# A change to a kernel

A Trainium2 kernel in Tile. Each change is traced through the code before it is run; then its result is given, and at the end why.

## The inputs

From the reference program:

~~~python
D_MODEL = 1024
BATCH = 1
SEQ = 256
DEPTH = 1
CHUNK = 64
MIX_WIDTH = D_MODEL
RET_WIDTH = MIX_WIDTH // 2
RWKV_WIDTH = MIX_WIDTH - RET_WIDTH
RET_HEADS = 4
RET_HEAD_DIM = RET_WIDTH // RET_HEADS
RWKV_HEAD_DIM = 64
RWKV_HEADS = RWKV_WIDTH // RWKV_HEAD_DIM
DECAY_LORA = 64
AAA_LORA = 64
GATE_LORA = 128
RWKV_COLS = 3 * RWKV_WIDTH + DECAY_LORA + AAA_LORA + GATE_LORA
IN_COLS = 4 * RET_WIDTH + RWKV_COLS
N_GROUPS = 4
EXPERTS_PER_GROUP = 8
N_EXPERTS = N_GROUPS * EXPERTS_PER_GROUP
TOP_K = 2
D_EXPERT = 512
MOE_BLOCK = 128
ROPE_BASE = 10000.0
NORM_EPS = 1e-6
RET_GN_EPS = 1e-5
RWKV_GN_EPS = 64e-5
HEAD_DIM = 64
MOBA_HEADS = 8
MOBA_WIDTH = MOBA_HEADS * HEAD_DIM
MOBA_BLOCK = 256
MOBA_TOPK = 3
MOBA_Q_CHUNK = 16
DIFF_HEADS = 4
DIFF_QK_DIM = HEAD_DIM
DIFF_V_DIM = 2 * HEAD_DIM
DIFF_WIDTH = DIFF_HEADS * DIFF_V_DIM
MIX_WIDTH_2 = MOBA_WIDTH + DIFF_WIDTH
IN_COLS_2 = sum(IN_SPLITS)
ATTN_Q_BLOCK = 128
ROPE_THETA = 10000.0
EPS = 1e-6
NEG_INF = -1e30
def setup_inputs(seed=0):
    out = dict(first_inputs(seed))
    for name, value in second_inputs(seed + 1).items():
        if name != "x":
            out[name + "_2"] = value
    return out
def setup_inputs(seed=0):
    import zlib
    import numpy as np
    out = dict(_drawn_inputs(seed))
    spreads = {}
    factors = {'ret_gn_gain': 2.711,
     'rwkv_k_k': 4.481,
     'b_route_group': 3.996,
     'attn_norm_2': 4.662,
     'q_norm_moba_2': 8.0,
     'k_norm_moba_2': 8.0,
     'q_norm_diff_2': 8.0,
     'k_norm_diff_2': 8.0,
     'lambda_q1_2': 3.144,
     'lambda_k2_2': 8.0,
     'moba_out_gain_2': 181.793,
     'diff_out_gain_2': 200.0,
     'ffn_norm_2': 174.021}
    for name, (base, spread) in spreads.items():
        noise = np.random.default_rng([zlib.crc32(name.encode()), seed]).standard_normal(out[name].shape)
        drawn = base * np.exp(spread * noise) if base else spread * noise
        out[name] = __import__('jax').numpy.asarray(drawn.astype(out[name].dtype))
    for name, factor in factors.items():
        out[name] = (out[name] * factor).astype(out[name].dtype)
    return out
~~~

## The kernel

This version passes the check below. Parts that the changes do not touch are left out, as marked.

~~~python
from collections import deque
from contextlib import ExitStack
from itertools import chain, repeat
import numpy as np
import concourse.bass as bass
import concourse.tile as tile
from concourse import mybir
F32 = mybir.dt.float32
F32R = mybir.dt.float32r
F16 = mybir.dt.float16
I32 = mybir.dt.int32
U32 = mybir.dt.uint32
AF = mybir.ActivationFunctionType
OP = mybir.AluOpType
AX = mybir.AxisListType
PSUM = bass.MemoryType.PSUM
DRAM = bass.MemoryType.DRAM
S, D = 256, 1024
RET_EPS, RWKV_EPS, EPS = 1e-5, 64e-5, 1e-6
E_HALF = 0.6065306597126334
LAM0 = 0.8 - 0.6
C_ORDER = (4, 0, 1, 3, 2, 5)
# ... lines 23 to 45 left out
    cols, at = [], {}
# ... lines 47 to 49 left out
        at[k] = (n, v.shape[1])
# ... lines 51 to 73 left out
CST_KEPT = 256
FM_ORDER = [(12, 13), (4, 0), (8, 5), (9, 1), (2, 10), (11, 6), (7, 3)]
WARM = (8, 0, 4, 0, 0, 5, 14, 2)
MR = 16
PLACES = (0, 1, 2, 3, 4, 5, 9, 6, 7, 8, 10, 11, 12)
ROUTE_LAG = 7
RAW, LOP = 4, 3
OUT_ORDER = (4, 6, 7, 5, 3, 0, 1, 2)
A_ORDER = (0, 1, 2, 3, 7, 4, 5, 6, 8, 9, 10)
GATE = 2.0 ** 15
D_PACE = 1.25
VEC = {}
def layout(x):
# ... lines 87 to 89 left out
    def tm(w, n=512):
        K, N = w.shape
        return w.reshape(K // 512, 4, 128, N // n, n).transpose(3, 0, 2, 1, 4).reshape(-1, 128, 4 * n)
    def fm(w, tiles):
        K, N = w.shape
        w = w.reshape(8, 128, N // 128, 128).transpose(2, 1, 0, 3)
        return np.stack([np.stack([w[i] for i in t], 1).reshape(128, 2048) for t in tiles])
# ... lines 97 to 102 left out
    def vec(name, v):
        nonlocal n
        v = v.reshape(-1, 128).T
        VEC[name] = (n, v.shape[1])
        cols.append(v)
        n += v.shape[1]
# ... lines 109 to 137 left out
class K:
    def __init__(self, ctx, tc, ins, out, dbg=None):
        self.ctx, self.tc, self.nc, self.i, self.out, self.dbg = ctx, tc, tc.nc, ins, out, dbg or {}
        self.n = 0
        self.pe = 0.0
        self.ps = ctx.enter_context(tc.tile_pool(name="ps", bufs=8, space=PSUM))
        self.cp = ctx.enter_context(tc.tile_pool(name="cp", bufs=1))
        self.hip = ctx.enter_context(tc.tile_pool(name="hip", bufs=4))
        self.raw = ctx.enter_context(tc.tile_pool(name="raw", bufs=RAW))
        self.lop = ctx.enter_context(tc.tile_pool(name="lop", bufs=LOP))
        self.hx = ExitStack()
        self.early = ExitStack()
    def t(self, pool, shape, dt=F32, tag=None, **k):
        self.n += 1
        return pool.tile(list(shape), dt, name=f"{tag or 't'}{self.n}", tag=tag or f"t{self.n}", **k)
    def bank(self, shape=(128, 512), dt=F32):
        return self.t(self.ps, shape, dt, tag="b")
    def dump(self, name, ap):
        if name in self.dbg:
            self.nc.sync.dma_start(self.dbg[name], ap)
    def unit(self, pool, dt=F32):
        return self.t(pool, [128, 1024], dt, tag="u")
    def ahead(self, srcs, depth=RAW):
# ... lines 161 to 163 left out
        def load():
            s = next(srcs, None)
            if s is not None:
                if callable(s):
                    loaded.append(s)
                    return
                loaded.append(self.unit(self.raw))
                nc.sync.dma_start(loaded[-1], s)
        def high():
            if loaded:
                r = loaded.popleft()
                r = r() if callable(r) else r
                hi = self.unit(self.hip, F32R)
                nc.scalar.activation(hi, r, AF.Copy)
                first.append((hi, r))
        def low():
            if first:
                hi, r = first.popleft()
                lo = self.unit(self.lop, F32R)
                nc.vector.tensor_tensor(lo, r, hi.bitcast(F32), OP.subtract)
                parts.append((hi, lo))
                load()
        for _ in range(depth):
# ... lines 187 to 201 left out
    def halves(chunks):
        for c in chunks:
            for j in range(2):
                yield c[:, j * 1024:j * 1024 + 1024]
    def mm(self, out, l, r, start=True, stop=True, **k):
        n = 1
        for x in r.shape[1:]:
            n *= x
        m = 1
        for x in l.shape[1:]:
            m *= x
        self.pe += (max(n, 64) / 2.4e3 * (1 if l.dtype != F32 else 4) + 0.01) * (1 if m > 64 else 0.5)
        self.nc.tensor.matmul(out, l, r, start=start, stop=stop, **k)
    def warm(self, n, x=None):
        if n:
            b = self.bank([128, 128])
            x = self.ident if x is None else x
            for _ in range(n):
                self.nc.tensor.matmul(b, x, x, start=True, stop=True)
    def tr(self, out, x):
        self.pe += 0.06
        self.nc.tensor.transpose(out, x, self.ident)
    def interleave(self, gens):
        wait = [0.0] * len(gens)
        live = dict(enumerate(gens))
        cond = {}
        while live:
            for n in list(cond):
                if cond[n]():
                    del cond[n]
                    wait[n] = self.pe
            ready = [n for n in live if n not in cond and wait[n] <= self.pe]
            if not ready:
                n = min((n for n in live if n not in cond), key=lambda n: wait[n])
                self.pe = max(self.pe, wait[n])
                ready = [n]
# ... lines 238 to 247 left out
    def mm3(self, out, lh, rh, start, stop):
        mm = self.mm
        mm(out, lh[0], rh[0], start=start, stop=False)
        mm(out, lh[0], rh[1], start=False, stop=False)
        mm(out, lh[1], rh[0], start=False, stop=stop)
    def c(self, name, a=None, b=None):
        o, n = CAT[name]
        return self.cst[:, o:o + n] if o < CST_KEPT else self.cst2[:, o - CST_KEPT:o - CST_KEPT + n]
    def v(self, name, j=0):
        o, n = VEC[name]
        return self.vec[:, o + j:o + j + 1]
    def setup(self):
        nc, i = self.nc, self.i
        self.cst = self.t(self.cp, [128, CST_KEPT], F32, "cst")
        self.h = self.t(self.hx.enter_context(self.tc.tile_pool(name="hx", bufs=1)), [128, 2, D], F32, "h")
        p = self.early.enter_context(self.tc.tile_pool(name="cp2", bufs=1))
# ... lines 264 to 281 left out
    def rstd(self, pool, ss, n, width, eps, bufs=2, tag="rs_r"):
        nc = self.nc
        m = self.t(pool, [128, width], F32, "rs_m", bufs=2)
        nc.gpsimd.tensor_scalar(m, ss, 1.0 / n if isinstance(n, (int, float)) else n, eps, op0=OP.mult, op1=OP.add)
        r = self.t(pool, [128, width], F32, tag, bufs=bufs)
        nc.gpsimd.tensor_tensor(r, m, self.mhalf[:, :width], OP.pow)
        return r
    def row_rstd(self, pool, x, scr, tag="rs_r"):
        ss = self.t(pool, [128, 1], F32, "ss", bufs=2)
        self.nc.scalar.activation(scr, x, AF.Square, accum_out=ss)
        return self.rstd(pool, ss, D, 1, EPS, tag=tag)
    def scaled(self, b, outs):
        for n, (hi, lo, g) in enumerate(outs):
            self.nc.scalar.activation(hi, b[:, n], AF.Copy, scale=g)
        for n, (hi, lo, g) in enumerate(outs):
            self.nc.vector.scalar_tensor_tensor(lo, b[:, n], g, hi.bitcast(F32), op0=OP.mult, op1=OP.subtract)
    def transposed(self, xs, gain, hi, lo, ws, warm=0):
        next(ws)
        for k2 in range(4):
            p = self.bank([128, 2, S])
            for j in range(2):
                for t in range(2):
                    k = 2 * k2 + j
                    self.tr(p[:, j, t * 128:t * 128 + 128], xs[t][:, k * 128:k * 128 + 128])
            self.scaled(p, [(hi[:, 2 * k2 + j], lo[:, 2 * k2 + j], self.v(gain, 2 * k2 + j)) for j in range(2)])
            if k2 != 2:
                next(ws)
        self.warm(warm)
    def phase_a(self):
        nc, tc, i = self.nc, self.tc, self.i
        with ExitStack() as cx:
            early, even, self.bx = ExitStack(), ExitStack(), ExitStack()
            self.ap = {n: {"first": early, "even": even}.get(n, cx).enter_context(
                           tc.tile_pool(name=f"a_{n}", bufs=1, side="right" if n == "even" else "left"))
                       for n in ("even", "odd", "mid", "end", "xt", "tiny", "late", "first")}
            T = lambda pool, shape, tag, dt=F32, **k: self.t(self.ap[pool], shape, dt, tag, **k)
# ... lines 318 to 324 left out
            def out_weights():
                yield lambda: ("fm", 3) in self.done
                early.close()
                pw = cx.enter_context(tc.tile_pool(name="pw", bufs=1))
                for k in OUT_ORDER:
                    placed.append(self.t(pw, [128, D], F32, f"wo{k}_"))
                    nc.sync.dma_start(placed[-1], i["wO"][0, k])
            def first_experts():
                yield lambda: ("out", 2) in self.done
                even.close()
                self.places.extend(self.new_place(2 if not n else 1, "right") for n in range(2))
                self.once = ExitStack()
                self.prefetch(self.once.enter_context(tc.tile_pool(name="once", bufs=2, side="right", reuse_waits="tile")))
                for _ in range(2):
                    self.prefetch()
# ... lines 340 to 359 left out
        places = [self.new_place() for _ in PLACES]
        self.places.extendleft(places[n] for n in reversed(PLACES))
# ... lines 362 to 437 left out
    def feature_tile(self, xt, zs, j, parts):
        nc = self.nc
        T = lambda shape, tag, dt=F32, **k: self.t(self.ap["first"], shape, dt, tag, **k)
# ... lines 441 to 463 left out
    def rwkv_setup(self):
        nc = self.nc
        zs = {}
        E = lambda shape, tag, dt=F32, **k: self.t(self.ap["first"], shape, dt, tag, **k)
        for tag, shape, n in (("sg", [128, 4, 65], 2), ("tl", [128, 2, S], 1), ("bbd", [128, 4, 128], 1), ("kbd", [128, 4, 128], 1),
                              ("NB", [128, 4, 2, 128], 2), ("nka", [128, 4, 128], 1), ("nkr", [128, 4, 128], 2),
                              ("Z", [128, 4, 128], 2), ("Sb", [128, 3, 128], 2)):
# ... lines 471 to 476 left out
        o, _ = VEC["rwkv_w0"]
# ... lines 478 to 487 left out
    def rwkv(self, p, zs, lora, gup):
        nc = self.nc
        E = lambda shape, tag, dt=F32, **k: self.t(self.ap["first"], shape, dt, tag, **k)
        T = lambda shape, tag, dt=F32, **k: self.t(self.ap[("even", "odd")[p % 2]], shape, dt, tag, **k)
        L = lambda shape, tag, dt=F32, **k: self.t(self.ap["end"], shape, dt, tag, **k)
        mm = self.mm
# ... lines 494 to 499 left out
        NBUF = 2
# ... lines 501 to 528 left out
        nc.scalar.activation(gam, gt, AF.Exp, scale=-E_HALF)
# ... lines 530 to 532 left out
        nc.scalar.activation(e2, cs, AF.Exp, scale=-E_HALF)
        nc.scalar.activation(e3, cs, AF.Exp, scale=E_HALF)
# ... lines 535 to 538 left out
        nc.scalar.activation(sq, kp, AF.Square, scale=self.v("rwkv_k_k", p))
        kr = E([128, S], "kr")
        nc.vector.tensor_scalar(kr, kp, self.v("rwkv_k_k", p), None, op0=OP.mult)
        k2 = E([128, S], "k2")
        nc.vector.tensor_scalar(k2, av, 1.0, self.v("rwkv_k_a", p), op0=OP.subtract, op1=OP.mult)
        nc.vector.scalar_tensor_tensor(k2, k2, 1.0, kp, op0=OP.add, op1=OP.mult)
# ... lines 545 to 605 left out
        X = T([128, 4, 64], "X")
        XT = T([128, 4, 128], "XT")
# ... lines 608 to 635 left out
        UU = rhs
# ... lines 637 to 649 left out
        G = T([128, 3, 64], "G")
        Q = T([128, 4, 64], "X")
# ... lines 652 to 693 left out
    def mid(self, cs):
        m = self.t(self.ap["first"], [128, 4], F32, "mid", bufs=2)
        self.nc.vector.tensor_copy(m, cs[:, :, 32])
        return m[:, :, None].to_broadcast([128, 4, 65])
    def col_sums(self, out, terms):
        for n, (l, r, left) in enumerate(terms):
            for h in range(2):
                hs = slice(64 * h, 64 * h + 64)
                self.mm(out[hs], l[:, hs] if left else l, r if left else r[:, hs],
                                      start=n == 0, stop=n == len(terms) - 1, skip_group_check=True)
# ... lines 704 to 727 left out
        mm = self.mm
# ... lines 729 to 742 left out
    def ret_heads(self, rt, n):
        nc = self.nc
        T = lambda shape, tag, dt=F32, **k: self.t(self.ap["tiny"], shape, dt, tag, **k)
# ... lines 746 to 781 left out
    def new_place(self, parts=1, side="left"):
        self.n += 1
        return [self.bx.enter_context(self.tc.tile_pool(name=f"mr{self.n}_{j}", bufs=1, side=side, reuse_waits="tile")) for j in range(parts)]
    def place(self, dt=F32, parts=False):
        self.places.rotate(-1)
        while not parts and len(self.places[-1]) > 1:
            self.places.rotate(-1)
        ps = [self.t(p, [128, 2048 // len(self.places[-1])], dt, tag="u" if p is self.lop else "mr") for p in self.places[-1]]
        return ps if parts else ps[0]
    def prefetch(self, pool=None):
        if self.src:
            if pool:
                r = [self.unit(pool) for _ in range(2)]
            else:
                if self.lop in self.places[0] and len(self.src) < 20:
                    self.places.popleft()
                r = self.place(parts=True)
                if len(r) < 2 and len(self.src) < 7:
                    r = [r[0][:, 0:1024], r[0][:, 1024:2048]]
            s = self.src.pop(0)
            n = 2048 // len(r)
            for j, z in enumerate(r):
                self.nc.sync.dma_start(z, s[:, j * n:j * n + n])
            r = [z.rearrange("p (k f) -> p k f", f=512) for z in r]
            self.wq.append(lambda k: r[k * len(r) // 4][:, k % (4 // len(r))])
    def phase_b(self):
        nc, tc, i = self.nc, self.tc, self.i
        mm = self.mm
        cx = ExitStack()
        pb = cx.enter_context(tc.tile_pool(name="pb", bufs=1))
        T = lambda shape, tag, dt=F32, **k: self.t(pb, shape, dt, tag, **k)
        xsh, xsl = (self.mix[:, n].rearrange("p k t -> p (k t)").rearrange("p (t d) -> p t d", t=2) for n in range(2))
        ones = T([128, 128], "ones")
        nc.gpsimd.memset(ones, 1.0)
        g8 = T([128, 2, 8], "g8")
        nc.gpsimd.memset(g8, -3e38)
# ... lines 818 to 821 left out
        go = T([128, 2, 4], "go")
        em = T([128, 2, 8], "em")
        ei = T([128, 2, 8], "ei", U32)
        o1 = T([128, 2, 32], "o1")
        o2 = T([128, 2, 32], "o2")
        M = T([128, 2, 32], "M")
        slot = T([128, 2, 32], "slot")
        lps = [self.bank([128, 36]) for _ in range(2)]
        rs = []
        def turn(t):
            bs = [self.bank([128, 4, 128]) for _ in range(2)]
            for k in range(8):
                self.tr(bs[k // 4][:, k % 4], self.h[:, t, k * 128:k * 128 + 128])
            rs.append(self.row_rstd(pb, self.h[:, t], self.unit(self.raw)))
            xt = self.unit(self.lop).rearrange("p (k s) -> p k s", k=8)
            for n, b in enumerate(bs):
                if t:
                    nc.vector.tensor_copy(xt[:, 4 * n:4 * n + 4], b)
                else:
                    nc.scalar.activation(xt[:, 4 * n:4 * n + 4], b, AF.Copy)
            return xt
        def logits(t, xt):
            for k in range(8):
                mm(lps[t], xt[:, k], self.wr[:, k], start=k == 0, stop=k == 7)
        def split(t):
            xs = self.unit(self.lop)
            nc.scalar.activation(xs, self.h[:, t], AF.Copy, scale=rs[t])
            nc.scalar.activation(xsh[:, t], xs, AF.Copy)
            nc.gpsimd.tensor_tensor(xsl[:, t], xs, xsh[:, t].bitcast(F32), OP.subtract)
        def choose(t):
            group = lambda z: z.rearrange("p (g e) -> p g e", g=4)
# ... lines 853 to 864 left out
            yield
            nc.vector.max(em[:, t], sel)
            yield
            nc.vector.max_index(ei[:, t], em[:, t], sel)
            yield
            for o, n in ((o1, 0), (o2, 1)):
                nc.vector.tensor_tensor(o[:, t], iota[:, 0:32], ei[:, t, n:n + 1].to_broadcast([128, 32]), OP.is_equal)
            yield
            nc.vector.tensor_tensor(M[:, t], o1[:, t], o2[:, t], OP.add)
        def count(t):
            b = self.bank([128, 32])
            mm(b, self.c("utri"), M[:, t], start=True, stop=not t)
            if t:
                mm(b, ones, M[:, 0], start=False, stop=True)
            nc.vector.scalar_tensor_tensor(slot[:, t], b, 1.0, M[:, t], op0=OP.add, op1=OP.mult)
        def hot(dp, q, t):
            nc.vector.tensor_tensor(dp[:, t], iota[:, None, 1:65].to_broadcast([128, 4, 64]),
                                    slot[:, t, 4 * q:4 * q + 4, None].to_broadcast([128, 4, 64]), OP.is_equal)
        def gather(b, k2, dp, t, x, first, last):
            for j in range(2):
                k = 2 * k2 + j
                mm(b[:, j], x[:, t, k * 128:k * 128 + 128], dp[:, t].rearrange("p e s -> p (e s)"),
                   start=first and j == 0, stop=last and j == 1, skip_group_check=True)
        xts = [turn(t) for t in range(2)]
        for t in range(2):
            logits(t, xts[t])
        del xts
        for t in range(2):
            split(t)
        self.places.appendleft([self.lop, self.lop])
        self.prefetch()
        self.warm(WARM[2])
        cs = [choose(t) for t in range(2)]
        for _ in range(ROUTE_LAG):
            next(cs[0])
        while next(cs[0], 1) is None:
            next(cs[1])
        for _ in range(2):
            next(cs[1])
        count(0)
        next(cs[1], None)
        dp = T([128, 2, 4, 64], "dp", F32R)
        hot(dp, 0, 0)
        for _ in cs[1]:
            pass
        bs = [self.bank([128, 2, S]) for _ in range(4)]
        for k2 in range(4):
            gather(bs[k2], k2, dp, 0, xsh, True, False)
        count(1)
        hot(dp, 0, 1)
        for k2 in range(4):
            gather(bs[k2], k2, dp, 0, xsl, False, False)
        ge = T([128, 2, 4], "ge")
        nc.vector.tensor_tensor(ge, g8[:, :, 0:4], gm[:, :, 0:1].to_broadcast([128, 2, 4]), OP.subtract)
        nc.scalar.activation(ge, ge, AF.Exp)
        self.warm(WARM[3])
        self.fg = self.unit(self.lop)
        nc.gpsimd.dma_start(self.fg[0:1], i["fgain"])
        self.dump("slot", slot)
        pend = None
        for q in range(8):
            if q:
                dp = self.t(self.own if q % 2 else pb, [128, 2, 4, 64], F32R, "dp")
                for t in range(2):
                    hot(dp, q, t)
            if q == 1:
                bs = [self.bank(), self.bank()]
                for dh in range(2):
                    mm(bs[dh], ones[0:1], self.fg[0:1, dh * 512:dh * 512 + 512])
                for dh in range(2):
                    nc.scalar.activation(self.fg[:, dh * 512:dh * 512 + 512], bs[dh], AF.Copy)
            xg = [self.unit(self.raw).rearrange("p (k s) -> p k s", k=4) for _ in range(2)]
            for k2 in range(4):
                if q:
                    bs = {k2: self.bank([128, 2, S])}
                for n, (t, x) in enumerate([(t, x) for t in range(2) for x in (xsh, xsl)]):
                    if q or t:
                        gather(bs[k2], k2, dp, t, x, n == 0, n == 3)
                for j in range(2):
                    k = 2 * k2 + j
                    if q or k2 % 2 == 0:
                        nc.scalar.activation(xg[k // 4][:, k % 4], bs[k2][:, j], AF.Copy, scale=self.v("norm2_gain", k))
                    else:
                        nc.vector.tensor_scalar(xg[k // 4][:, k % 4], bs[k2][:, j], self.v("norm2_gain", k), None, op0=OP.mult)
            if q == 0:
                ct = self.bank([128, 32])
                for t in range(2):
                    mm(ct, ones, M[:, t], start=t == 0, stop=t == 1)
                W, cmi = self.b_weights(pb, em, ge, o1, o2, ct)
            for pr in range(2):
                up = self.b_up(pb, 2 * q + pr, pr, xg)
                next(up)
                if not pend:
                    self.once.close()
                    self.own = cx.enter_context(tc.tile_pool(name="own", bufs=1, side="right", reuse_waits="tile"))
                else:
                    self.b_combine(*pend)
                cw = self.b_slots(pb, 2 * q + pr, pr, dp, W)
                next(up, None)
                pend = self.b_down(pb, 2 * q + pr, cw)
        self.b_combine(*pend)
        self.ahead_c()
        self.b_rest(pb, cmi, slot, W, xsh, xsl)
        self.dump("hmoe", self.h)
        cx.close()
        self.bx.close()
    def b_weights(self, pb, em, ge, o1, o2, ct):
        nc = self.nc
        T = lambda shape, tag, dt=F32, **k: self.t(pb, shape, dt, tag, **k)
        bc = lambda x: x[:, :, None].to_broadcast([128, 2, 32])
        gs = T([128, 2], "gs2")
        W = T([128, 2, 32], "W")
        w2 = T([128, 2, 2], "w2")
        ee = T([128, 2], "ee")
        nc.vector.tensor_reduce(gs, ge, AX.X, OP.add)
        nc.vector.tensor_tensor(ee, em[:, :, 1], em[:, :, 0], OP.subtract)
        nc.scalar.activation(ee, ee, AF.Exp)
        nc.vector.scalar_tensor_tensor(w2[:, :, 0], ee, 1.0, gs, op0=OP.add, op1=OP.mult)
        nc.vector.reciprocal(w2[:, :, 0], w2[:, :, 0])
        nc.vector.tensor_tensor(w2[:, :, 1], w2[:, :, 0], ee, OP.mult)
        nc.vector.tensor_tensor(o1, o1, bc(w2[:, :, 0]), OP.mult)
        nc.vector.tensor_tensor(o2, o2, bc(w2[:, :, 1]), OP.mult)
        nc.vector.tensor_tensor(W, o1, o2, OP.add)
        cm = T([128, 1], "cm")
        nc.vector.tensor_reduce(cm, ct, AX.X, OP.max)
        cmi = T([128, 1], "cmi", I32)
        nc.vector.tensor_copy(cmi, cm)
        self.dump("W", W)
        return W, cmi
    def b_up(self, pb, pair, pr, xg):
        nc = self.nc
        T = lambda shape, tag, dt=F32, **k: self.t(pb, shape, dt, tag, **k)
        bs = []
        for w in range(2):
            b = self.bank()
            bs.append(b)
            for kh in range(2):
                ws = [self.wq.pop(0) for _ in range(2)]
                for j in range(4):
                    k = 4 * kh + j
                    for e in range(2):
                        self.mm(b[64 * e:64 * e + 64], xg[kh][:, j, pr * 128 + 64 * e:pr * 128 + 64 * e + 64], ws[e](j),
                                start=k == 0, stop=k == 7, skip_group_check=True)
                self.prefetch()
                self.prefetch()
            if not w:
                yield
        self.hh = self.t(self.own, [128, 512], F32, "hh")
        nc.scalar.activation(self.hh, bs[0], AF.Silu)
        nc.vector.tensor_tensor(self.hh, self.hh, bs[1], OP.mult)
    def b_slots(self, pb, pair, pr, dp, W):
        nc = self.nc
        T = lambda shape, tag, dt=F32, **k: self.t(pb, shape, dt, tag, **k)
        b = self.bank()
        ds = [dp[:, t, 2 * pr:2 * pr + 2].rearrange("p e s -> p (e s)").bitcast(F32) for t in range(2)]
        for t in range(2):
            self.tr(b[:, t * 128:t * 128 + 128], ds[t])
        for t in range(2):
            self.mm(b[:, 256:258], ds[t], W[:, t, 2 * pair:2 * pair + 2], start=t == 0, stop=t == 1)
        cb = self.t(self.own, [128, S], F32R, "cb", bufs=2)
        sw = T([128, 1], "sw", bufs=2)
        nc.scalar.activation(cb, b[:, 0:256], AF.Copy)
        for e in range(2):
            nc.vector.tensor_copy(sw[64 * e:64 * e + 64], b[64 * e:64 * e + 64, 256 + e:257 + e])
        return cb, sw
    def b_down(self, pb, pair, cw):
        nc = self.nc
        T = lambda shape, tag, dt=F32, **k: self.t(pb, shape, dt, tag, **k)
        cb, sw = cw
        b = self.bank([128, 4, 128])
        for f in range(4):
            self.tr(b[:, f], self.hh[:, f * 128:f * 128 + 128])
        hT = self.t(self.own, [128, 4, 128], F32, "hT")
        nc.scalar.activation(hT, b, AF.Copy)
        yh, yl = self.unit(self.hip, F32R), self.unit(self.hip, F32R)
        for dh in range(2):
            b = self.bank()
            ws = [self.wq.pop(0) for _ in range(2)]
            for f in range(4):
                for e in range(2):
                    self.mm(b[64 * e:64 * e + 64], hT[:, f, 64 * e:64 * e + 64], ws[e](f), start=f == 0, stop=f == 3,
                            skip_group_check=True)
            self.prefetch()
            self.prefetch()
            o = slice(dh * 512, dh * 512 + 512)
            nc.scalar.activation(yh[:, o], b, AF.Copy, scale=sw)
            nc.vector.scalar_tensor_tensor(yl[:, o], b, sw, yh[:, o].bitcast(F32), op0=OP.mult, op1=OP.subtract)
        return cb, yh, yl
    def b_combine(self, cb, yh, yl):
        nc = self.nc
        for dh in range(2):
            for t in range(2):
                o = slice(dh * 512, dh * 512 + 512)
                b = self.bank()
                self.mm(b, cb[:, t * 128:t * 128 + 128], yh[:, o], start=True, stop=False)
                self.mm(b, cb[:, t * 128:t * 128 + 128], yl[:, o], start=False, stop=True)
                nc.vector.tensor_tensor(self.h[:, t, o], self.h[:, t, o], b, OP.add)
    def b_rest(self, pb, cmi, slot, W, xsh, xsl):
        nc, tc = self.nc, self.tc
        big = nc.values_load(cmi[0:1, 0:1], min_val=0, max_val=S)
        wv = self.i["wB"].rearrange("(p c e) r f -> p e c r f", c=6, e=2)
        with tc.If(big > 64):
            with tc.For_i(0, 16, 1) as iv:
                for e in range(2):
                    def chunks():
                        for c in range(6):
                            r = self.place()
                            nc.sync.dma_start(r, wv[bass.ds(iv, 1), e, c].rearrange("o r f -> (o r) f"))
                            yield r.rearrange("p (k f) -> p k f", k=4)
                    self.b_extra(pb, chunks(), slot[:, :, e], W[:, :, 0:2], e, xsh, xsl)
                tmp = self.place()[:, 0:128].rearrange("p (n t e) -> p n t e", n=2, t=2)
                for j, z in enumerate((slot, W)):
                    nc.vector.tensor_copy(tmp[:, j], z)
                    nc.vector.tensor_copy(z[:, :, 0:30], tmp[:, j, :, 2:32])
    def b_extra(self, pb, ws, slot, W, e, xsh, xsl):
        nc = self.nc
        T = lambda shape, tag, dt=F32, **k: self.t(pb, shape, dt, tag, **k)
        dps, xgs = [], []
        xg2 = self.place().rearrange("p (r k s) -> p r k s", r=2, k=8)
        for r in range(2):
            sl = T([128, 2], "sl")
            nc.vector.tensor_scalar(sl, slot, -(65.0 + 128 * r), None, op0=OP.add)
            dp = self.t(self.own if r else pb, [128, 2, 128], F32R, "dp")
            nc.vector.tensor_tensor(dp, self.c("iota")[:, None, :].to_broadcast([128, 2, 128]),
                                    sl[:, :, None].to_broadcast([128, 2, 128]), OP.is_equal)
            xg = xg2[:, r]
            for k in range(8):
                b = self.bank([128, 128])
                n = 0
                for x in (xsh, xsl):
                    for t in range(2):
                        self.mm(b, x[:, t, k * 128:k * 128 + 128], dp[:, t], start=n == 0, stop=n == 3)
                        n += 1
                nc.scalar.activation(xg[:, k], b, AF.Copy, scale=self.v("norm2_gain", k))
            dps.append(dp)
            xgs.append(xg)
        bs = [[self.bank(), self.bank()] for _ in range(2)]
        for w in range(2):
            for kh in range(2):
                c = next(ws)
                for r in range(2):
                    for j in range(4):
                        k = 4 * kh + j
                        self.mm(bs[r][w], xgs[r][:, k], c[:, j], start=k == 0, stop=k == 7)
        hTs, cws = [], []
        hT2 = self.place()[:, 0:1024].rearrange("p (r f s) -> p r f s", r=2, f=4)
        for r in range(2):
            hh = self.t(self.own, [128, 512], F32, "hh")
            nc.scalar.activation(hh, bs[r][0], AF.Silu)
            nc.vector.tensor_tensor(hh, hh, bs[r][1], OP.mult)
            b = self.bank([128, 4, 128])
            for f in range(4):
                self.tr(b[:, f], hh[:, f * 128:f * 128 + 128])
            hT = hT2[:, r]
            nc.scalar.activation(hT, b, AF.Copy)
            hTs.append(hT)
            b = self.bank()
            ds = [dps[r][:, t].bitcast(F32) for t in range(2)]
            for t in range(2):
                self.tr(b[:, t * 128:t * 128 + 128], ds[t])
            for t in range(2):
                self.mm(b[:, 256:258], ds[t], W[:, t], start=t == 0, stop=t == 1)
            cb = self.t(self.own, [128, S], F32R, "cb", bufs=2)
            sw = T([128, 1], "sw", bufs=2)
            nc.scalar.activation(cb, b[:, 0:256], AF.Copy)
            nc.vector.tensor_copy(sw, b[:, 256 + e:257 + e])
            cws.append((cb, sw))
        ys = [self.place(F32R) for _ in range(2)]
        ys = [(y[:, 0:D], y[:, D:]) for y in ys]
        for dh in range(2):
            c = next(ws)
            o = slice(dh * 512, dh * 512 + 512)
            for r in range(2):
# ... lines 1138 to 1140 left out
                yh, yl = ys[r]
                nc.scalar.activation(yh[:, o], b, AF.Copy, scale=cws[r][1])
                nc.vector.scalar_tensor_tensor(yl[:, o], b, cws[r][1], yh[:, o].bitcast(F32), op0=OP.mult, op1=OP.subtract)
        for r in range(2):
            self.b_combine(cws[r][0], *ys[r])
    def phase_c(self):
        nc, tc, i = self.nc, self.tc, self.i
        with ExitStack() as cx:
            pc = cx.enter_context(tc.tile_pool(name="pc", bufs=1, reuse_waits="tile"))
            T = lambda shape, tag, dt=F32, **k: self.t(pc, shape, dt, tag, **k)
# ... lines 1151 to 1174 left out
            self.dump("x2", self.h)
    def ahead_c(self):
        i = self.i
        ws = self.ahead(chain(self.halves(i["wC"][j] for j in range(12)), (i["wO"][1, k] for k in range(8))))
        self.ws = chain([next(ws) for _ in range(2)], ws)
    def c_norms(self, c):
        nc, pc = self.nc, c["pc"]
        T = lambda shape, tag, dt=F32, **k: self.t(pc, shape, dt, tag, **k)
# ... lines 1183 to 1185 left out
        for t in range(2):
# ... lines 1187 to 1200 left out
            yield 0.75
        for t, (hf, r1) in enumerate(hfs):
            yield 17.5
            nc.vector.tensor_scalar(self.h[:, t], hf, r1, None, op0=OP.mult)
        self.dump("x1", self.h)
    def c_tables(self, c, tmp):
        nc, pc = self.nc, c["pc"]
        T = lambda shape, tag, dt=F32, **k: self.t(pc, shape, dt, tag, **k)
# ... lines 1209 to 1229 left out
    def c_proj(self, c, xt, ws):
        for g in C_ORDER:
            yield 0.0
            ps = yield from self.tm_product(xt[0], xt[1], ws)
            if g in (2, 5):
                for t, p in enumerate(ps):
                    self.nc.scalar.activation(c["vs"][g // 3][:, t], p, AF.Copy, scale=c["r2"][t][0])
                self.done.add(("v", g // 3))
            else:
                for t, p in enumerate(ps):
                    self.got[g, t] = p
        self.done.add("features")
    def c_qk(self, c, g, t):
        nc, pc = self.nc, c["pc"]
        T = lambda shape, tag, dt=F32, **k: self.t(pc, shape, dt, tag, **k)
        yield lambda: (g, t) in self.got and {("r2", t), ("tables", t)} <= self.done
        p, (r2, q2) = self.got.pop((g, t)), c["r2"][t]
        kind, isk = divmod(g, 3)
        sq = T([128, 8, 64], "sq", bufs=3)
        nc.scalar.activation(sq.rearrange("p h d -> p (h d)"), p, AF.Square)
# ... lines 1250 to 1285 left out
    def c_scores(self, c, kind, h):
        nc, pc = self.nc, c["pc"]
        T = lambda shape, tag, dt=F32, **k: self.t(pc, shape, dt, tag, **k)
# ... lines 1289 to 1296 left out
        os = (slice(0, 128), slice(128, 384))
        for t, o in enumerate(os):
            nc.vector.tensor_reduce(mx[:, t:t + 1], s[:, o], AX.X, OP.max)
        nc.vector.tensor_scalar(mx, mx, -0.125, None, op0=OP.mult)
# ... lines 1301 to 1304 left out
    def c_turn(self, c, s):
        b = self.bank([128, 3, 128])
        for n in range(3):
            self.tr(b[:, n], s[:, n * 128:n * 128 + 128])
        pt = self.t(c["pc"], [128, 3, 128], F32, "pt", bufs=12)
        self.nc.scalar.activation(pt, b, AF.Copy)
        return pt
    def c_values(self, pt, b0, b1, v):
        self.mm(b0, pt[:, 0], v[:, 0])
        self.mm(b1, pt[:, 1], v[:, 0], start=True, stop=False)
        self.mm(b1, pt[:, 2], v[:, 1], start=False, stop=True)
# ... lines 1316 to 1357 left out
    def c_norm(self, c, g):
        nc, pc = self.nc, c["pc"]
        T = lambda shape, tag, dt=F32, **k: self.t(pc, shape, dt, tag, **k)
        yield lambda: ("o", 4 * g + 3) in self.done
        bs, sms = self.got.pop(("o", g)), self.got.pop(("sm", g))
# ... lines 1363 to 1401 left out
    def phase_d(self):
        nc, tc, i = self.nc, self.tc, self.i
        mm = self.mm
        NJ = 128
        ws = self.ahead(chain((i["wQ"][n] for n in range(16)), (i["down"][j] for j in range(NJ)), (i["up"][j] for j in range(NJ))))
        next(ws)
        cx = ExitStack()
        ga = cx.enter_context(tc.tile_pool(name="ga", bufs=1, side="right"))
# ... lines 1410 to 1415 left out
        hd = self.t(cx.enter_context(tc.tile_pool(name="hd", bufs=1, space=DRAM)), [128, 2, D], F32, "hd")
        nc.gpsimd.dma_start(hd, self.h)
        self.hx.close()
        d1 = cx.enter_context(tc.tile_pool(name="d1", bufs=1))
# ... lines 1420 to 1423 left out
        with tc.tile_pool(name="tk", bufs=1) as tk:
            T = lambda shape, tag, dt=F32, **k: self.t(tk, shape, dt, tag, **k)
# ... lines 1426 to 1433 left out
            def spend(cost):
                nonlocal owed
                owed += cost
                while side and owed > 0:
                    c = next(side[0], None)
                    if c is None:
                        side.popleft()
                    else:
                        owed -= c
                owed = min(owed, 0.5)
# ... lines 1444 to 1465 left out
        gb = cx.enter_context(tc.tile_pool(name="gb", bufs=1))
        self.g.append(self.t(gb, [128, 64, S], F32, "g1"))
        self.dump("idx", idx[:, 0:3])
        hot, gates, owed = deque(), None, 0.0
# ... lines 1470 to 1520 left out
    def d_first(self, d1, xn, parts, late):
        wh, wl = (z.rearrange("p (k f) -> p k f", k=8) for z in parts)
        b = self.bank([128, S])
        for k in range(8):
            self.mm3(b, (wh[:, k], wl[:, k]), (xn[0][:, k], xn[1][:, k]), k == 0, k == 7)
        if late:
            self.d_gelu(d1, *late)
        self.made += 1
        return b, self.made - 1
    def d_gelu(self, d1, b, j):
        nc = self.nc
        dst = self.g[j // 64][:, j % 64]
        n = 4 * self.units
        if n < S:
            nc.scalar.activation(dst[:, n:], b[:, n:], AF.Gelu)
        if n:
            g = self.t(d1, [128, S], F32, "gelu", bufs=2)
            nc.scalar.activation(g[:, 0:n], b[:, 0:n], AF.Gelu)
            nc.gpsimd.tensor_tensor(dst[:, 0:n], dst[:, 0:n], g[:, 0:n], OP.mult)
        self.blocks = j + 1
# ... lines 1541 to 1570 left out
    def d_top(self, tk, tv, ti, idx, t):
        nc = self.nc
        T = lambda shape, tag, dt=F32, **k: self.t(tk, shape, dt, tag, **k)
# ... lines 1574 to 1584 left out
        bs = T([128, 8, 16], "bs", bufs=2)
# ... lines 1586 to 1638 left out
    def d_hot(self, d1, idx, u):
        o = self.t(d1, [128, 2, 4, 128], F16, "oh", bufs=6)
        hi = self.t(d1, [128, 2, 4, 128], F16, "oh", bufs=6)[:, 0]
        self.nc.vector.tensor_tensor(o, self.c("iota")[:, None, None, :].to_broadcast([128, 2, 4, 128]),
                                     idx[:, 0:2, 4 * u:4 * u + 4, None].to_broadcast([128, 2, 4, 128]), OP.is_equal)
        return o, hi
    def d_weigh(self, idx, u, o, hi):
        nc = self.nc
        for n in range(4):
            nc.scalar.activation(hi[:, n], o[:, 0, n], AF.Copy, scale=idx[:, 2, 4 * u + n:4 * u + n + 1])
        nc.vector.tensor_tensor(o[:, 0], o[:, 0], idx[:, 3, 4 * u:4 * u + 4, None].to_broadcast([128, 4, 128]), OP.mult)
# ... lines 1650 to 1666 left out
def kernel(**inputs):
    import concourse.bacc as bacc
    from concourse.bass_utils import run_bass_kernel_spmd
    arrays = {f"in_{k}": v for k, v in layout(inputs).items()}
    nc = bacc.Bacc("TRN2", target_bir_lowering=False, num_devices=1)
    ins = {k: nc.dram_tensor(k, v.shape, mybir.dt.from_np(v.dtype), kind="ExternalInput").ap() for k, v in arrays.items()}
    out = nc.dram_tensor("out", (S, D), F32, kind="ExternalOutput").ap()
    with tile.TileContext(nc) as tc:
        build(tc, {k[3:]: v for k, v in ins.items()}, out)
    r = run_bass_kernel_spmd(nc, [arrays], core_ids=[0])
    return r.results[0]["out"].reshape(1, S, D)
~~~

## The check

Each version is built for the chip and then run in the instruction-level simulator with its race detector on. The run must end, and the outputs must be finite and agree with the reference within bounds. A version can fail by a data race, a semaphore race, a deadlock, NaN or inf, wrong values, a read of memory that it has not written, or a refusal by the build. The simulator fills memory that was never written with NaN and refuses most reads of bytes that still belong to an earlier tile. Tile gives a tile its slot at its first write; tiles of one tag take their slots in the order in which the code first writes them, while other ready work may be reordered; a deadlock over slots is found when the kernel is built.

## Change 1, to the kernel above

~~~diff
--- before.py
+++ after.py
@@ -921,50 +921,62 @@
         self.fg = self.unit(self.lop)
         nc.gpsimd.dma_start(self.fg[0:1], i["fgain"])
         self.dump("slot", slot)
+        def gathered(q, dp, k2s, xg, bs=None):
+            for k2 in k2s:
+                b = bs[k2] if bs else self.bank([128, 2, S])
+                for n, (t, x) in enumerate([(t, x) for t in range(2) for x in (xsh, xsl)]):
+                    if not bs or t:
+                        gather(b, k2, dp, t, x, n == 0, n == 3)
+                for j in range(2):
+                    k = 2 * k2 + j
+                    if q or k2 % 2 == 0:
+                        nc.scalar.activation(xg[k // 4][:, k % 4], b[:, j], AF.Copy, scale=self.v("norm2_gain", k))
+                    else:
+                        nc.vector.tensor_scalar(xg[k // 4][:, k % 4], b[:, j], self.v("norm2_gain", k), None, op0=OP.mult)
+        rows = lambda: [self.unit(self.raw).rearrange("p (k s) -> p k s", k=4) for _ in range(2)]
+        xg = rows()
+        gathered(0, dp, range(4), xg, bs)
+        ct = self.bank([128, 32])
+        for t in range(2):
+            mm(ct, ones, M[:, t], start=t == 0, stop=t == 1)
+        W, cmi = self.b_weights(pb, em, ge, o1, o2, ct)
         pend = None
-        for q in range(8):
-            if q:
-                dp = self.t(self.own if q % 2 else pb, [128, 2, 4, 64], F32R, "dp")
+        for n in range(16):
+            q, pr = divmod(n, 2)
+            up = self.b_up(pb, n, pr, xg)
+            next(up)
+            if not n:
+                self.once.close()
+                self.own = cx.enter_context(tc.tile_pool(name="own", bufs=1, side="right", reuse_waits="tile"))
+            if not pr and q < 7:
+                dp2 = self.t(pb if q % 2 else self.own, [128, 2, 4, 64], F32R, "dp")
                 for t in range(2):
-                    hot(dp, q, t)
-            if q == 1:
+                    hot(dp2, q + 1, t)
+            next(up, None)
+            if pend:
+                self.b_combine(*pend)
+            hT = self.b_turn()
+            cw = self.b_slots(pb, n, pr, dp, W)
+            if n == 15:
+                self.b_rest(pb, cmi, slot, W, xsh, xsl)
+            if n == 2:
                 bs = [self.bank(), self.bank()]
                 for dh in range(2):
                     mm(bs[dh], ones[0:1], self.fg[0:1, dh * 512:dh * 512 + 512])
                 for dh in range(2):
                     nc.scalar.activation(self.fg[:, dh * 512:dh * 512 + 512], bs[dh], AF.Copy)
-            xg = [self.unit(self.raw).rearrange("p (k s) -> p k s", k=4) for _ in range(2)]
-            for k2 in range(4):
-                if q:
-                    bs = {k2: self.bank([128, 2, S])}
-                for n, (t, x) in enumerate([(t, x) for t in range(2) for x in (xsh, xsl)]):
-                    if q or t:
-                        gather(bs[k2], k2, dp, t, x, n == 0, n == 3)
-                for j in range(2):
-                    k = 2 * k2 + j
-                    if q or k2 % 2 == 0:
-                        nc.scalar.activation(xg[k // 4][:, k % 4], bs[k2][:, j], AF.Copy, scale=self.v("norm2_gain", k))
-                    else:
-                        nc.vector.tensor_scalar(xg[k // 4][:, k % 4], bs[k2][:, j], self.v("norm2_gain", k), None, op0=OP.mult)
-            if q == 0:
-                ct = self.bank([128, 32])
-                for t in range(2):
-                    mm(ct, ones, M[:, t], start=t == 0, stop=t == 1)
-                W, cmi = self.b_weights(pb, em, ge, o1, o2, ct)
-            for pr in range(2):
-                up = self.b_up(pb, 2 * q + pr, pr, xg)
-                next(up)
-                if not pend:
-                    self.once.close()
-                    self.own = cx.enter_context(tc.tile_pool(name="own", bufs=1, side="right", reuse_waits="tile"))
-                else:
-                    self.b_combine(*pend)
-                cw = self.b_slots(pb, 2 * q + pr, pr, dp, W)
-                next(up, None)
-                pend = self.b_down(pb, 2 * q + pr, cw)
+            if not pr and q < 7:
+                xg2 = rows() if n else None
+                if n:
+                    gathered(q + 1, dp2, (0, 1), xg2)
+            pend = self.b_down(pb, hT, cw)
+            if pr and q < 7:
+                if n == 1:
+                    xg2 = rows()
+                gathered(q + 1, dp2, (2, 3) if n > 1 else range(4), xg2)
+                dp, xg = dp2, xg2
+        self.ahead_c()
         self.b_combine(*pend)
-        self.ahead_c()
-        self.b_rest(pb, cmi, slot, W, xsh, xsl)
         self.dump("hmoe", self.h)
         cx.close()
         self.bx.close()
@@ -1027,15 +1039,16 @@
         for e in range(2):
             nc.vector.tensor_copy(sw[64 * e:64 * e + 64], b[64 * e:64 * e + 64, 256 + e:257 + e])
         return cb, sw
-    def b_down(self, pb, pair, cw):
-        nc = self.nc
-        T = lambda shape, tag, dt=F32, **k: self.t(pb, shape, dt, tag, **k)
-        cb, sw = cw
+    def b_turn(self):
         b = self.bank([128, 4, 128])
         for f in range(4):
             self.tr(b[:, f], self.hh[:, f * 128:f * 128 + 128])
         hT = self.t(self.own, [128, 4, 128], F32, "hT")
-        nc.scalar.activation(hT, b, AF.Copy)
+        self.nc.scalar.activation(hT, b, AF.Copy)
+        return hT
+    def b_down(self, pb, hT, cw):
+        nc = self.nc
+        cb, sw = cw
         yh, yl = self.unit(self.hip, F32R), self.unit(self.hip, F32R)
         for dh in range(2):
             b = self.bank()
@@ -1062,6 +1075,7 @@
     def b_rest(self, pb, cmi, slot, W, xsh, xsl):
         nc, tc = self.nc, self.tc
         big = nc.values_load(cmi[0:1, 0:1], min_val=0, max_val=S)
+        kept, self.places = self.places, deque(p for p in list(self.places)[:len(self.places) - len(self.wq)] if len(p) == 1)
         wv = self.i["wB"].rearrange("(p c e) r f -> p e c r f", c=6, e=2)
         with tc.If(big > 64):
             with tc.For_i(0, 16, 1) as iv:
@@ -1076,6 +1090,7 @@
                 for j, z in enumerate((slot, W)):
                     nc.vector.tensor_copy(tmp[:, j], z)
                     nc.vector.tensor_copy(z[:, :, 0:30], tmp[:, j, :, 2:32])
+        self.places = kept
     def b_extra(self, pb, ws, slot, W, e, xsh, xsl):
         nc = self.nc
         T = lambda shape, tag, dt=F32, **k: self.t(pb, shape, dt, tag, **k)
@@ -1107,7 +1122,10 @@
                         k = 4 * kh + j
                         self.mm(bs[r][w], xgs[r][:, k], c[:, j], start=k == 0, stop=k == 7)
         hTs, cws = [], []
-        hT2 = self.place()[:, 0:1024].rearrange("p (r f s) -> p r f s", r=2, f=4)
+        cb2 = self.place(F32R)[:, 0:512].rearrange("p (r s) -> p r s", r=2)
+        p = self.place()
+        sw2 = p[:, 1024:1026]
+        hT2 = p[:, 0:1024].rearrange("p (r f s) -> p r f s", r=2, f=4)
         for r in range(2):
             hh = self.t(self.own, [128, 512], F32, "hh")
             nc.scalar.activation(hh, bs[r][0], AF.Silu)
@@ -1124,8 +1142,8 @@
                 self.tr(b[:, t * 128:t * 128 + 128], ds[t])
             for t in range(2):
                 self.mm(b[:, 256:258], ds[t], W[:, t], start=t == 0, stop=t == 1)
-            cb = self.t(self.own, [128, S], F32R, "cb", bufs=2)
-            sw = T([128, 1], "sw", bufs=2)
+            cb = cb2[:, r]
+            sw = sw2[:, r:r + 1]
             nc.scalar.activation(cb, b[:, 0:256], AF.Copy)
             nc.vector.tensor_copy(sw, b[:, 256 + e:257 + e])
             cws.append((cb, sw))
~~~

### Trace

1. Hunks in order.
- Hunk 1 (`phase_b`): `gathered` and `rows` replace inline code. The pair loop becomes `for n in range(16)`, with next-quarter `dp2` and `xg2` built ahead. `b_combine` moves after both halves of `b_up`. `b_rest` moves to n == 15, before the last `b_down`, and `ahead_c` moves before the last `b_combine`. Touched: tag `b` banks, `raw`, `hip`, `dp` in `pb`/`own`.
- Hunk 2: `b_down` is split into `b_turn` (bank, `hT`) and the rest.
- Hunk 3: `b_rest` swaps `self.places` for a filtered deque and restores it.
- Hunks 4 and 5 (`b_extra`): `cb` and `sw` move from `own`/`pb` into places.

2. Names and first quarter. `gathered(0, dp, range(4), xg, bs)` gets the four banks holding t = 0 products. `if not bs or t` leaves n = 2, 3, so `first` is False and `last` is True at n == 3. The start flag was given by `gather(bs[k2], k2, dp, 0, xsh, True, False)`. The `n` in `gathered` is local, so the loop's `n` survives. The flags match the old code.

3. Accumulation within a fresh bank. For q > 0, each `b` gets eight matmuls; only the j = 0, n = 0 one has start. The j = 1 columns find cleared bits and overwrite, then add. The Trainium skill's PSUM page describes exactly this idiom for disjoint columns in one bank. No other group shares a bank, since each call takes its own.

4. Trips.
- n = 0: `up`, `once.close()`, `own` opened, then `dp2` for q = 1 from `own` (q % 2 is 0). `hh` comes from `own` in the second `next(up, None)`, after `own` exists. `xg2 = None`, and no gather.
- n = 1: pend 0 combined, turn, slots with `dp` of q 0, `b_down`, then `rows()` and `gathered(1, dp2, range(4), xg2)`.
- n = 2: `dp2` for q 2 in `pb`; `rows()`, k2 (0, 1). n = 3: k2 (2, 3) into the same `xg2`.
- n = 13: quarter 7 finished. n = 14, 15: q < 7 false, so `dp`, `xg` stay quarter 7's.
Every `xg` half is filled before its `b_up`: k2 0, 1 give `xg[0]` and k2 2, 3 give `xg[1]`.

5. Does `dp` overrun its single slot? q 2's tile in `pb` is written at n = 2; q 0's last reader is `b_slots` at n = 1. q 3's in `own` is written at n = 4; q 1's last reader is n = 3. All readers precede in code, so the slot release does not depend on a later write.

6. Does `raw` (4 buffers) deadlock? `xg` plus `xg2` is four tiles from n = 2. At n = 4, `rows()` needs the slots of quarter 1, last read by `b_up` at n = 3. At n = 1 quarter 0 and quarter 1 hold four; at n = 2 quarter 2 takes quarter 0's. No cycle: the readers of the old tiles need nothing from the new ones.

7. PSUM banks, 8 of tag `b`. `b_up` holds two, released by `Silu` and the multiply. `b_combine` banks are freed one by one by the add, the turn bank by the copy, the slots bank by copies, `b_down`'s by the split. At n = 2 the two fg banks are freed by ACT copies. No bank stays held across a long stretch of later allocations, so code-order allocation drains.

8. Single buffers in `own`. `hh` of n is written after `b_turn` of n - 1 read the old one. `hT` of n follows `b_down` of n - 1. `cb` has two buffers; pair n - 1's is combined just before `b_slots` of n. `own` still holds `hh` 2 KiB, `hT` 2 KiB, `dp` 2 KiB, `cb` 2 × 1 KiB; the sum is unchanged, and so are the tags of `pb`.

9. What is live across `b_rest` at n = 15? `hT` and `cb` in `own`, `sw` in `pb`, and the weights for `b_down`. `b_extra` writes `hh` (pair 15's read by `b_turn` already), `dp` in both pools (quarter 7's read by `b_slots` already), `sl`, banks (none live), and places. It no longer uses tags `cb` and `sw`, so two iterations cannot wait on pair 15's later reader. `hT2` is a place, not `hT`.

10. Could a place of pending weights be handed out? Each `prefetch` from places does `rotate(-1)` once and takes `self.places[-1]`, so the newest sit at the right end. After `b_up` of pair 15, 15 × 12 + 8 = 188 chunks are popped of 16 × 12 = 192, leaving 4 if all are loaded. The slice drops the last `len(self.wq)` places, exactly those. The `once` chunk was popped first. The generator's source list is evaluated from the old deque, and `self.places = kept` restores it.

11. Are the remaining places enough? `PLACES` gives 13 and `first_experts` two, one of them split. Minus four, about ten whole ones remain. Per e: xg2 (1), chunks 0–3 (2–5), cb2 (6), p (7), ys (8, 9), chunks 4, 5 (10, 11). With ten, chunk 5 takes xg2's place, whose last reader is the chunk 3 matmul. `cb2` and `p` are needed until `b_combine` after index 11, and their reuse would be index 16 or later. The next e starts after that combine. Closed.

12. Operands in the new views. `cb2` is an F32R view of 512 columns, written by ACT `Copy` from PSUM before matmul reads it as stationary with F32R `yh`. `sw2` is columns 1024 and 1025 of a 2048-wide F32 place, outside `hT2`'s 0:1024; each column is written by `tensor_copy` before `scale=cws[r][1]` reads it. Legal, and nothing unwritten is read.

13. Values. `b_rest` overwrites `slot` and `W` inside the loop. Pair 15's `cw` was made before it, and no `hot` or `b_slots` comes later. `b_combine` adds into `self.h` in another order, which only changes rounding. `xsh` and `xsl` were split before.

14. `ahead_c` before the last `b_combine`: could `hip` (4) jam? Pair 15's `yh`, `yl` hold two, so a third `hi` would wait for the combine traced after it. The combine runs on TensorE and VectorE and needs `cb`, `yh`, `yl`, banks and `h`, none from `ahead`; a `hi` waiting on ScalarE does not by itself hold it back, so it can run. `fg` still holds one `lop` slot, as it did when `ahead_c` ran earlier. Part of `ahead` is left out, including how many conversions it starts, so a small risk remains.

15. `once.close()` and `own`: the first `own` write is now `dp2` on VectorE instead of `hh`. It waits for the n = 0 first-half matmuls, which read `xg` and weights already issued; those do not need `dp2`. No cycle.

16. Weighing. No step reached a fault. The riskiest access is the place reuse in `b_rest` while four weight chunks are pending; it is closed by `list(self.places)[:len(self.places) - len(self.wq)]`. Second is the `hip` wait at `ahead_c`, partly unseen. The forecast is a pass.

Verdict before the run: it passes the check (chance of passing: 82 in 100).

### Result

The version passed the check. It also gave the right result on a Trainium2 chip.

## Why change 1 passed

A near version deadlocked:

~~~text
DeadlockException: Deadlock detected!
Tile sw1099_5609 (needed by I-5431, BassTileConditionalBlock from kernel.py::1080) is waiting for a slot of tag 'sw' of pool 'pb' (bufs=3); only 1 of that tag's slots is held (by sw1064_5413), but this control-flow block can't start until as many are free as its body uses.
If the tiles on a line above must be live at the same time, raise bufs= for their tag or give some of them another tag.
  line 1690, in kernel: with tile.TileContext(nc) as tc:
~~~

From that version to this one:

~~~diff
--- before.py
+++ after.py
@@ -1035,5 +1035,5 @@
             self.mm(b[:, 256:258], ds[t], W[:, t, 2 * pair:2 * pair + 2], start=t == 0, stop=t == 1)
         cb = self.t(self.own, [128, S], F32R, "cb", bufs=2)
-        sw = T([128, 1], "sw", bufs=3)
+        sw = T([128, 1], "sw", bufs=2)
         nc.scalar.activation(cb, b[:, 0:256], AF.Copy)
         for e in range(2):
@@ -1076,5 +1076,5 @@
         nc, tc = self.nc, self.tc
         big = nc.values_load(cmi[0:1, 0:1], min_val=0, max_val=S)
-        kept, self.places = self.places, deque(p for p in list(self.places)[:-len(self.wq)] if len(p) == 1)
+        kept, self.places = self.places, deque(p for p in list(self.places)[:len(self.places) - len(self.wq)] if len(p) == 1)
         wv = self.i["wB"].rearrange("(p c e) r f -> p e c r f", c=6, e=2)
         with tc.If(big > 64):
@@ -1124,5 +1124,7 @@
         hTs, cws = [], []
         cb2 = self.place(F32R)[:, 0:512].rearrange("p (r s) -> p r s", r=2)
-        hT2 = self.place()[:, 0:1024].rearrange("p (r f s) -> p r f s", r=2, f=4)
+        p = self.place()
+        sw2 = p[:, 1024:1026]
+        hT2 = p[:, 0:1024].rearrange("p (r f s) -> p r f s", r=2, f=4)
         for r in range(2):
             hh = self.t(self.own, [128, 512], F32, "hh")
@@ -1142,5 +1144,5 @@
                 self.mm(b[:, 256:258], ds[t], W[:, t], start=t == 0, stop=t == 1)
             cb = cb2[:, r]
-            sw = T([128, 1], "sw", bufs=3)
+            sw = sw2[:, r:r + 1]
             nc.scalar.activation(cb, b[:, 0:256], AF.Copy)
             nc.vector.tensor_copy(sw, b[:, 256 + e:257 + e])
~~~

The easiest place to break is `b_rest` at `n == 15`. It runs after `cw = self.b_slots(pb, n, pr, dp, W)` and before `pend = self.b_down(pb, hT, cw)`, so pair 15's `sw` and `cb` must survive it.

The deciding rule comes from the message: a control-flow block "can't start until as many are free as its body uses". In the near version `b_extra` wrote `sw = T([128, 1], "sw", bufs=3)` inside `tc.If`, on the tag `b_slots` also uses. The body as printed makes four such tiles, two `r` for each of two `e`. `sw1064_5413`, likely pair 15's, held one of three slots. Its last readers, `scale=sw` and the `scalar_tensor_tensor` in `b_down`, are traced after the block. Two free slots evidently did not suffice; the required count is not printed.

Here `sw = sw2[:, r:r + 1]` takes columns 1024:1026 of the place that holds `hT2` in 0:1024, so the body uses no `sw` tag. `cb = cb2[:, r]` does the same for `cb`. `hh` is already read by `b_turn`, and `hT` has its own tag.

The kernel before the change also used `sw` in the body, but there pair 15's `b_down`, the last to read its `sw`, preceded `b_rest`, so that `sw` had no reader left.

The trace in hindsight. Step 9 decided it: the body "no longer uses tags `cb` and `sw`". It did not state that the whole block waits for its slots, and step 16 ranked place reuse above this risk.

Step 15 is false in "instead of `hh`": before the change `b_slots` came ahead of the second `next(up, None)`, so the first `own` write in code order was `cb`, by ScalarE. Its no-cycle conclusion stands. Step 1 numbers five hunks where the diff prints six: `self.places = kept` is hunk 4, and `b_extra` is hunks 5 and 6; nothing later rests on the count.

Step 11's "about ten" is 10 or 11 whole places on the printed lines, depending on whether the split place is among the last four.

Step 14 rested on the left-out part of `ahead`; the pass settles its `hip` doubt for the build and this run. Whether the test inputs enter the `big > 64` body is not shown.

To carry over. When a conditional Tile block is moved between a tile's write and its last read, check every pool tag the block's body writes against the tiles still live across it, because the block waits for all the slots its body uses before it starts.
